# A change to a kernel

A Trainium2 kernel in raw Bass. Each change is traced through the code before it is run; then its result is given, and at the end why.

## The inputs

From the reference program:

~~~python
D_MODEL = 1024
BATCH = 1
SEQ = 256
DEPTH = 2
CHUNK = 64
PLE_DIM = 256
EPS = 1e-6
N_EVEN = (DEPTH + 1) // 2
N_ODD = DEPTH // 2
MIX_WIDTH = D_MODEL
A_HEADS = 8
A_HEAD_DIM = MIX_WIDTH // 2 // A_HEADS
A_WIDTH = A_HEADS * A_HEAD_DIM
GMLP_BLOCK = 128
B_WIDTH = MIX_WIDTH - A_WIDTH
CONV_W = 3
AB_IN = 2 * A_WIDTH + 3 * B_WIDTH
C_HEAD_DIM = 128
C_HEADS = D_MODEL // C_HEAD_DIM
C_WIDTH = C_HEADS * C_HEAD_DIM
D_FF = ((8 * D_MODEL // 3 + 127) // 128) * 128
N_EXPERTS = 8
TOP_K = 2
E_FF = 7 * D_MODEL // 2
kernel_name = "hybrid_gmlp_shortconv_hgrn2_moe_trunk"
_drawn_inputs = setup_inputs
def setup_inputs(seed: int = 0) -> dict:
    key = jax.random.key(seed)
    ks = iter(jax.random.split(key, 32))
    f32 = jnp.float32
    def nrm(shape, scale):
        return jax.random.normal(next(ks), shape, f32) * scale
    return {
        "x": nrm((BATCH, SEQ, D_MODEL), 1.0),
        "p": nrm((DEPTH, BATCH, SEQ, PLE_DIM), 1.0),
        "norm_g": 1.0 + nrm((DEPTH, 4, D_MODEL), 0.1),
        "w_in_ab": nrm((N_EVEN, D_MODEL, AB_IN), D_MODEL ** -0.5),
        "a_ln_g": 1.0 + nrm((N_EVEN, A_WIDTH), 0.1),
        "a_ln_b": nrm((N_EVEN, A_WIDTH), 0.1),
        "a_ws": nrm((N_EVEN, A_HEADS, GMLP_BLOCK, GMLP_BLOCK), GMLP_BLOCK ** -0.5),
        "a_bs": 1.0 + nrm((N_EVEN, A_HEADS, GMLP_BLOCK), 0.1),
        "b_conv": nrm((N_EVEN, CONV_W, B_WIDTH), CONV_W ** -0.5),
        "w_out_ab": nrm((N_EVEN, MIX_WIDTH, D_MODEL), MIX_WIDTH ** -0.5),
        "ffn_w_gu": nrm((N_EVEN, D_MODEL, 2 * D_FF), D_MODEL ** -0.5),
        "ffn_w_down": nrm((N_EVEN, D_FF, D_MODEL), D_FF ** -0.5),
        "w_in_c": nrm((N_ODD, D_MODEL, 4 * C_WIDTH), D_MODEL ** -0.5),
        "lb_param": nrm((DEPTH, C_WIDTH), 0.5),
        "c_onorm_g": 1.0 + nrm((N_ODD, C_WIDTH), 0.1),
        "w_out_c": nrm((N_ODD, C_WIDTH, D_MODEL), C_WIDTH ** -0.5),
        "w_router": nrm((N_ODD, D_MODEL, N_EXPERTS), D_MODEL ** -0.5),
        "b_router": nrm((N_ODD, N_EXPERTS), 0.01),
        "e_w_gu": nrm((N_ODD, N_EXPERTS, D_MODEL, 2 * E_FF), D_MODEL ** -0.5),
        "e_w_down": nrm((N_ODD, N_EXPERTS, E_FF, D_MODEL), E_FF ** -0.5),
        "ple_w_proj": nrm((DEPTH, PLE_DIM, D_MODEL), PLE_DIM ** -0.5),
        "ple_w_gate": nrm((DEPTH, D_MODEL, D_MODEL), D_MODEL ** -0.5),
    }
def setup_inputs(seed=0):
    import zlib
    import numpy as np
    out = dict(_drawn_inputs(seed))
    spreads = {}
    factors = {}
    for name, (base, spread) in spreads.items():
        noise = np.random.default_rng([zlib.crc32(name.encode()), seed]).standard_normal(out[name].shape)
        drawn = base * np.exp(spread * noise) if base else spread * noise
        out[name] = __import__('jax').numpy.asarray(drawn.astype(out[name].dtype))
    for name, factor in factors.items():
        out[name] = (out[name] * factor).astype(out[name].dtype)
    return out
~~~

## The kernel

This version passes the check below. Parts that the changes do not touch are left out, as marked.

~~~python
from contextlib import ExitStack
import concourse.bass as bass
from concourse import mybir
ALU = mybir.AluOpType
ACT = mybir.ActivationFunctionType
AXX = mybir.AxisListType.X
F32 = mybir.dt.float32
F32R = mybir.dt.float32r
BF16 = mybir.dt.bfloat16
I32 = mybir.dt.int32
U8 = mybir.dt.uint8
P = 128
RING = 6
# ... lines 14 to 16 left out
N = 512
EPS = 1e-6
V_N00, V_N02, V_N10, V_N12, V_LB0, V_LB1, V_ABS, V_CONV, V_ON, V_COLS = 0, 8, 16, 24, 32, 40, 48, 56, 68, 76
def trunk(nc, x_d, pT_d, columns_d, norm_g, w_in_ab, a_ln_g, a_ln_b, wsT_d, w_out_ab, ffn_w_gu,
# ... lines 21 to 26 left out
    FF = ffn_w_down.shape[1]
    FB = FF // 256
    E = e_w_down.shape[1]
    EF = e_w_down.shape[2]
    EU = EF // N
    ITEM = 6 * EU
    CAP = 96
    MAIN = 4 * CAP
    XTRA = T * P * 2 // (CAP + 1)
    assert 3 * CAP >= T * P
    ITEMS = E + XTRA
# ... lines 38 to 43 left out
    G_PLE0 = G_FFN + 3 * FB
    G_INC = G_PLE0 + 5
    G_OUTC = G_INC + 16
    G_MOE = G_OUTC + 4
    assert G_MOE % RING == 0 and ITEM % RING == 0 and G_MOE % RAW == 0
    with ExitStack() as ctx:
# ... lines 50 to 54 left out
        w_hi = sb("w_hi", [P, RING, GW], F32R)
        w_lo = sb("w_lo", [P, RING, GW], F32R)
# ... lines 57 to 63 left out
        he = sb("he", [P, MAIN])
        SC = sb("SC", [P, 9 * 1024 + 8])
        ident = sb("ident", [P, P])
        ident16 = sb("ident16", [P, P], BF16)
        ones = sb("ones", [P, P], BF16)
        before = sb("before", [P, P], BF16)
# ... lines 70 to 73 left out
        junk = sb("junk", [P, T * D], BF16)
# ... lines 75 to 86 left out
        PS = ctx.enter_context(nc.psum_tensor("PS", [P, 8, N], F32))
# ... lines 88 to 103 left out
        PAIRS = (FB - 3) // 2 - 1
# ... lines 105 to 109 left out
        hh = junk[:, :].bitcast(F32)[:, N:2 * N]
        selT = junk[:, :].bitcast(F32).rearrange("p (t n) -> p t n", t=T)[:, :, MAIN:N]
# ... lines 112 to 152 left out
        raw_full = [(sem(f"raw_full{i}a"), sem(f"raw_full{i}b")) for i in range(RING)]
        hi_done, lo_done, used = sem("hi_done"), sem("lo_done"), sem("used")
# ... lines 155 to 173 left out
        silu_done, h_ready, cur_step = sem("silu_done"), sem("h_ready"), sem("cur_step")
        hT_psum, hT_act, hT_ready = sem("hT_psum"), sem("hT_act"), sem("hT_ready")
# ... lines 176 to 200 left out
        def raw_slot(g):
            return g % RAW if g < G_MOE else g % RING
# ... lines 203 to 205 left out
        def raw_count(g, turns):
            if g < G_MOE:
                return turns * (16 * RING // RAW) + 16 * (g // RAW + 1)
            return turns * 16 + 16 * ((g - G_MOE) // RING + 1 + (G_MOE // RAW if g % RING < RAW else 0))
# ... lines 210 to 233 left out
        def _(sp):
            def load(g, src, turns=0, first=False):
                back = RAW if g < G_MOE or first else RING
                for s in range(2):
                    part = slice(s * HW, (s + 1) * HW)
                    if g >= RAW:
                        free = lo_done if g < G_MOE or first else used
                        sp.wait_ge(free, turns * 2 * RING + (2 * (g - back) + s + 1))
# ... lines 242 to 261 left out
            with sp.Fori(0, (FB - 1) // 2) as it:
# ... lines 263 to 265 left out
            load_down(G_PLE0 - 1, FB - 1)
# ... lines 267 to 283 left out
            def unit_gu(g, e, u, turns, first=False):
                for q in range(4):
                    if first and q == RAW:
                        sp.wait_ge(o_ready, T)
                    src = e_w_gu[bass.ds(e, 1), bass.ds(u * 4 + q, 1), :, :]
                    load(g + q, src.rearrange("e g p n -> p (e g n)"), turns, first and q < RAW)
            def unit_down(g, e, u, turns):
                for j in range(2):
                    for s in range(2):
                        src = dn[bass.ds(e, 1), bass.ds(u * (N * D) + (2 * j + s) * P * D, P * D)]
                        sp.wait_ge(used, turns * 2 * RING + (2 * (g + j - RING) + s + 1))
                        sp.dma_start(raw_part(g + j, s), src.rearrange("e (p m) -> p (e m)", p=P)).then_inc(
                            raw_full[raw_slot(g + j)][s], 16)
            def load_item(i, e, following):
                with sp.Fori(0, EU - 1) as u:
                    unit_gu(G_MOE + 4, e, u + 1, i * EU + u)
                    unit_down(G_MOE + 8, e, u, i * EU + u)
                if following is not None:
                    unit_gu(G_MOE + ITEM - 2, following, 0, i * EU)
                    unit_down(G_MOE + ITEM + 2, e, EU - 1, i * EU)
                else:
                    unit_down(G_MOE + ITEM - 2, e, EU - 1, i * EU)
                    load_proj(1, G_MOE + ITEM, i * EU)
# ... lines 307 to 311 left out
            last_item = sp.value_load(itab[0:1, 0:1], min_val=E - 1, max_val=ITEMS - 1)
            with sp.If(last_item > E - 1):
                with sp.Fori(E - 1, last_item) as i:
# ... lines 315 to 317 left out
            e = sp.value_load(itab[0:1, bass.ds(last_item - (E - 2), 1)], min_val=0, max_val=E - 1)
            load_item(last_item, e, None)
            load_gate(1, G_MOE + 1, last_item * EU + EU)
# ... lines 321 to 327 left out
        def _(pool):
# ... lines 329 to 333 left out
            step(pool.memset(ident[:, :], 0.0))
            step(pool.affine_select(out=ident[:, :], in_=ident[:, :], compare_op=ALU.not_equal, fill=1.0, base=0,
# ... lines 336 to 403 left out
            last_item = pool.value_load(itab[0:1, 0:1], min_val=E - 1, max_val=ITEMS - 1)
            with pool.Fori(1, last_item) as i:
                fetch_rows(i)
                write_rows(i)
            write_rows(last_item)
            pool.wait_ge(rows_written, last_item * 16 + 16)
            pool.wait_ge(gat_done, last_item * 2 + 4)
# ... lines 411 to 413 left out
            pool.wait_ge(used, last_item * (EU * 2 * RING) + (2 * (G_MOE + ITEM - 4)))
# ... lines 415 to 419 left out
        def _(pe):
            def split_matmul(out, a_hi, a_lo, b_hi, b_lo, start, stop):
                pe.matmul(out, a_hi, b_hi, start=start, stop=False, skip_group_check=True)
                pe.matmul(out, a_lo, b_hi, start=False, stop=False, skip_group_check=True)
                return pe.matmul(out, a_hi, b_lo, start=False, stop=stop, skip_group_check=True)
            banks_of = ((0, 1), (2, 3), (4, 5), (6, 7), (4, 6), (5, 7), (4, 1), (5, 2))
            OUT, OUT_FINAL = 4, 6
            def part(g, s, t, pair, h, first, last):
                for j in (2 * s, 2 * s + 1):
                    r = slice(j * N, (j + 1) * N)
                    tok = slice(t * P, (t + 1) * P)
                    m = split_matmul(PS[:, banks_of[pair][t], :], xT_hi[:, HK * h + j, tok], xT_lo[:, HK * h + j, tok],
                                     w_hi[:, g % RING, r], w_lo[:, g % RING, r],
                                     first and j == 0, last and j == HK - 1)
                return m
            def half_granule(g, pair, h, first, last, turns=0):
                for s in range(2):
                    pe.wait_ge(lo_done, turns * 2 * RING + (2 * g + s + 1))
                    for t in range(T):
                        m = part(g, s, t, pair, h, first, last)
                    m.then_inc(used, 1)
            def seg(g, pair, h, t, first, last, ready=None, closing=False, turns=0):
                if ready is not None:
                    pe.wait_ge(xT_ready, 2 * (ready + t) + h + 1)
                for s in range(2):
                    if t == 0:
                        pe.wait_ge(lo_done, turns * 2 * RING + (2 * g + s + 1))
                    m = part(g, s, t, pair, h, first, last)
                    if t == T - 1:
                        m.then_inc(used, 1)
# ... lines 450 to 452 left out
            def tile_by_tile(granules, ready, turn=(), closing=False, turns=0):
                for t in range(T):
                    for g, pair, h, first, last in granules:
                        if g == granules[-1][0] and t < len(turn):
                            turn[t]()
                        seg(g, pair, h, t, first, last, ready, closing and last, turns)
            def turn_half(src, t, b, final=False):
                for j in range(HK):
                    kt = HK * b + j
                    m = pe.transpose(PS[:, tile_bank(t, final) + b, j * P:(j + 1) * P], src[:, t, kt * P:(kt + 1) * P],
                                     ident[:, :])
# ... lines 464 to 472 left out
            def warm(n):
                for _ in range(n):
                    pe.matmul(PS[:, 2, :], zeros[:, 0:P], zeros[:, :], start=True, stop=True, skip_group_check=True)
            def hold(n, bank):
                for _ in range(n):
                    pe.matmul(PS[:, bank, :], zeros[:, 0:P], zeros[:, :], start=False, stop=True, skip_group_check=True)
# ... lines 479 to 490 left out
            for k in range(HK):
                for t in range(T):
                    c = (k % 2) * SEQ + t * P
                    m = pe.transpose(PS[:, 2 + k // 2, c:c + P], xb[:, t, k * P:(k + 1) * P], ident[:, :])
# ... lines 495 to 498 left out
            for k in range(HK):
                for t in range(T):
                    c = (k % 2) * SEQ + t * P
                    m = pe.transpose(PS[:, 4 + k // 2, c:c + P], bg[:, t, k * P:(k + 1) * P], ident[:, :])
# ... lines 503 to 507 left out
            for h in range(AH):
                o = PS[:, 2 + h // 4, (h % 4) * P:(h % 4 + 1) * P].rearrange("p (t d) -> p t d", t=T)
                m = pe.matmul(o, wsT[:, h, :], vc[:, :, h * AD:(h + 1) * AD], start=True, stop=True,
                              skip_group_check=True)
# ... lines 512 to 516 left out
            for k in range(HK):
                for t in range(T):
                    c = (k % 2) * SEQ + t * P
                    m = pe.transpose(PS[:, k // 2, c:c + P], ya[:, t, k * P:(k + 1) * P], ident[:, :])
# ... lines 521 to 532 left out
            def ffn_turn(n, b):
                pe.wait_ge(h_ready, n)
                hv = hh.rearrange("p (t q r) -> p t r q", t=T, r=2)
                for r in range(2):
                    for t in range(T):
                        c = (r * T + t) * P
                        m = pe.transpose(PS[:, 2 * (b % 2), c:c + P], hv[:, t, r, :], ident[:, :])
                m.then_inc(hT_psum, 1)
            def down_part(g, r, c, t, start, stop, turned=hT_views):
                w = slice(r * D + c * N, r * D + (c + 1) * N)
                return split_matmul(PS[:, 4 + 2 * t + c, :], turned[0][:, r * T + t, :], turned[1][:, r * T + t, :],
                                    w_hi[:, g % RING, w], w_lo[:, g % RING, w], start, stop)
            def down_half(g, r, turns=0, first=False):
                pe.wait_ge(lo_done, turns * 2 * RING + (2 * g + r + 1))
                for c in range(2):
                    for t in range(T):
                        m = down_part(g, r, c, t, first and r == 0, False)
                m.then_inc(used, 1)
            def ffn_down(g, n, turns=0, first=False):
                pe.wait_ge(hT_ready, n)
                for r in range(2):
                    down_half(g, r, turns, first)
            def ffn_last(g, n):
                pe.wait_ge(hT_ready, n)
                pe.wait_ge(lo_done, 2 * g + 2)
                for t in range(T):
                    for c in range(2):
                        for r in range(2):
                            m = down_part(g, r, c, t, False, r == 1, hT_last)
                            if t == T - 1 and c == 1:
                                m.then_inc(used, 1)
# ... lines 564 to 591 left out
            pe.wait_ge(hT_ready, FB - 1)
            down_half(G_FFN + 13, 0, PAIRS)
            ffn_turn(FB, 4)
            down_half(G_FFN + 13, 1, PAIRS)
            ffn_last(G_PLE0 - 1, FB)
            def proj_half(layer, g, kk, turns=0, counts=(1, 1)):
                pe.wait_ge(lo_done, turns * 2 * RING + (2 * g + kk + 1))
                for c in range(2):
                    for t in range(T):
                        a_hi, a_lo = (v[:, kk * T + t, :] for v in pT_split[layer])
                        w = slice(kk * D + c * N, kk * D + (c + 1) * N)
                        m = split_matmul(PS[:, embed_banks[layer][2 * c + t], :], a_hi, a_lo,
                                         w_hi[:, g % RING, w], w_lo[:, g % RING, w], kk == 0, kk == 1)
                if counts[kk]:
                    m.then_inc(used, counts[kk])
# ... lines 607 to 620 left out
            def proj_part(n, s):
# ... lines 622 to 625 left out
                m.then_inc(used, 1)
            def proj_quarter(n, s, t):
# ... lines 628 to 631 left out
                if t == T - 1:
                    m.then_inc(used, 1)
            def turn_heads(src, signal):
                for hd in range(HEADS):
                    for t in range(T):
                        c = (hd % 2) * SEQ + t * P
                        m = pe.transpose(PS[:, 4 + hd // 2, c:c + P], src[:, t, hd * P:(hd + 1) * P], ident[:, :])
                    if hd % 2:
                        m.then_inc(signal, 1)
            def level(n):
                pe.wait_ge(qk_ready, n + 1)
                for hd in range(HEADS):
                    for t in range(T):
                        if n == 0:
                            for a in range(0, P, 32):
                                c = (hd * T + t) * 32
                                strip = slice(t * P + a, t * P + a + 32)
                                m = pe.matmul(PS[a:a + 32, 4, c:c + 32], kT[:, hd, strip], qT[:, hd, strip],
                                              start=True, stop=True, skip_group_check=True)
                        elif n == 7:
                            c = (hd % 4 * T + t) * (P // 2)
                            half = slice(t * P, t * P + P // 2)
                            m = pe.matmul(PS[0:P // 2, level_bank(7) + hd // 4, c:c + P // 2], kT[:, hd, half],
                                          qT[:, hd, t * P + P // 2:(t + 1) * P], start=True, stop=True,
                                          skip_group_check=True)
                        elif n == 6:
                            for m_ in range(2):
                                a = m_ * (P // 2)
                                c = (hd % 4 * T + t) * (P // 2) + m_ * 32
                                m = pe.matmul(PS[a:a + 32, level_bank(6) + hd // 4, c:c + 32],
                                              kT[:, hd, t * P + a:t * P + a + 32],
                                              qT[:, hd, t * P + a + 32:t * P + a + 64], start=True, stop=True,
                                              skip_group_check=True)
                        else:
                            w = 2 ** (n - 1)
                            for a in range(0, P, 32):
                                c = (hd % 4 * T + t) * (P // 2) + a // 2
                                strip = slice(t * P + a, t * P + a + 32)
                                m = pe.matmul(PS[a:a + 32, level_bank(n) + hd // 4, c:c + 16].rearrange(
# ... lines 671 to 673 left out
                                              start=True, stop=True, skip_group_check=True)
# ... lines 675 to 711 left out
            def weigh_values(t):
                pe.wait_ge(attn_ready, t + 1)
                for hd in range(HEADS):
                    o = PS[:, o_bank(t) + hd // 4, (hd % 4) * P:(hd % 4 + 1) * P]
                    m = pe.matmul(o, attn[:, hd, t, :], iv[:, t, hd * HD:(hd + 1) * HD], start=True, stop=(t == 0),
                                  skip_group_check=True)
                    if t == 1:
                        m = pe.matmul(o, attx[:, hd, :], iv[:, 0, hd * HD:(hd + 1) * HD], start=False, stop=True,
                                      skip_group_check=True)
# ... lines 721 to 725 left out
            for hd in range(HEADS):
                m = pe.matmul(PS[:, 6 + hd // 4, (hd % 4) * P:(hd % 4 + 1) * P], kT[:, hd, 0:P], qT[:, hd, P:SEQ],
                              start=True, stop=True, skip_group_check=True)
# ... lines 729 to 742 left out
            for t in range(T):
# ... lines 744 to 747 left out
                for k in range(KT):
# ... lines 749 to 752 left out
                    m = pe.matmul(PS[:, 0, t * E:(t + 1) * E], x_cols[:, t, k, :], wr[:, k, :],
                                  start=(k == 0), stop=(k == KT - 1), skip_group_check=True)
# ... lines 755 to 758 left out
            pe.matmul(PS[:, 1, 0:E], before[:, :], chosen[:, 0, :], start=True, stop=True, skip_group_check=True)
            pe.matmul(PS[:, 1, E:2 * E], before[:, :], chosen[:, 1, :], start=True, stop=False, skip_group_check=True)
            pe.matmul(PS[:, 1, E:2 * E], ones[:, :], chosen[:, 0, :], start=False, stop=True,
                      skip_group_check=True).then_inc(cnt_done, 1)
            pe.matmul(PS[:, 4, 0:E], ones[:, :], chosen[:, 0, :], start=True, stop=False, skip_group_check=True)
            pe.matmul(PS[:, 4, 0:E], ones[:, :], chosen[:, 1, :], start=False, stop=True,
                      skip_group_check=True).then_inc(total_done, 1)
            def gather(quarter):
                for k in (2 * quarter, 2 * quarter + 1):
                    for t in range(T):
                        m = pe.matmul(PS[:, GATHERED[quarter], (k % 2) * P:(k % 2) * P + CAP], xn[:, t, k * P:(k + 1) * P],
                                      sel[:, t, 0:CAP], start=(t == 0), stop=(t == T - 1), skip_group_check=True)
                m.then_inc(gat_done, 1)
            def turn_sel():
                for t in range(T):
                    m = pe.matmul(PS[0:CAP, 3, t * P:(t + 1) * P], sel16[:, t, 0:CAP], ident16[:, :], start=True, stop=True,
                                  skip_group_check=True)
                m.then_inc(tsel_psum, 1)
            def turn_xg(n):
                pe.wait_ge(x_rows, n * 16)
                for k in range(KT):
                    m = pe.transpose(PS[:, 6 + k // HK, (k % HK) * P:(k % HK) * P + CAP], xg_rows[0:CAP, k * P:(k + 1) * P],
                                     ident[0:CAP, 0:CAP])
                    if k % HK == HK - 1:
                        m.then_inc(gat_done, 1)
            def turn_rows():
                for t in range(T):
                    for a in range(2):
                        for c in range(0, CAP, 32):
                            m = pe.matmul(PS[c:c + 32, 3, 0:2], sel16[:, t, c:c + 32], pick[:, t, a, :],
                                          start=(t == 0 and a == 0), stop=(t == T - 1 and a == 1), skip_group_check=True)
                m.then_inc(rows_psum, 1)
            def strips(bank, tokens, w, start, stop):
                for k in range(CAP // 32):
                    pe.matmul(PS[CAP:P, bank, k * P:(k + 1) * P], tokens[k], w[:, MAIN:N], start=start and k == 0, stop=stop,
                              skip_group_check=True)
                    m = pe.matmul(PS[32 * k:32 * (k + 1), bank, 0:MAIN], tokens[k], w[:, 0:MAIN], start=start, stop=stop,
                                  skip_group_check=True)
                return m
            def landed(g, s, turns):
                pe.wait_ge(raw_full[raw_slot(g)][s], raw_count(g, turns))
            def unit_gu(g, turns, sides=(0, 1), quarters=False):
                for side in sides:
                    for k in range(KT):
                        h, j = k // HK, k % HK
                        if quarters and j % 2 == 0:
                            pe.wait_ge((xg_act, xg_ready)[j // 2], h + 1)
                        granule = g + 2 * side + h
                        if j % 2 == 0:
                            landed(granule, j // 2, turns)
                        m = strips(side, [xe[:, k, c:c + 32] for c in range(0, CAP, 32)],
# ... lines 810 to 822 stand in the diff
                    tokens = [he[:, b * P + a:b * P + a + 32] for a in range(0, CAP, 32)]
                else:
                    tokens = [he[:, k * P + CAP:(k + 1) * P] for k in range(3)]
                return strips(4 + c, tokens, raw_part(g + j, r)[:, c * N:(c + 1) * N], start, stop)
            def unit_down(g, n, turns, first=False):
                pe.wait_ge(hT_ready, n)
                for j in range(2):
                    for r in range(2):
                        landed(g + j, r, turns)
                        for c in range(2):
                            m = down_round(g, j, r, c, first and j == 0 and r == 0, True)
                        m.then_inc(used, 1)
            def last_down(g, n, turns):
                pe.wait_ge(hT_ready, n)
                for j, r, c in ((0, 0, 0), (0, 0, 1), (0, 1, 0), (0, 1, 1), (1, 0, 0), (1, 1, 0), (1, 0, 1), (1, 1, 1)):
                    if c == 0:
                        landed(g + j, r, turns)
                    m = down_round(g, j, r, c, False, j == 1 and r == 1)
                    if c == 1:
                        m.then_inc(used, 1)
                    elif j == 1 and r == 1:
                        m.then_inc(y_half, 1)
            def item(i, last, first=False):
# ... lines 846 to 871 stand in the diff
                    pe.wait_ge(selT_ready, 1)
                    last_down(G_MOE + ITEM - 2, i * EU + (FB + EU), i * EU)
            warm(3)
            pe.wait_ge(xn_ready, T)
            pe.wait_ge(sel_ready, 1)
            for quarter in range(4):
                gather(quarter)
            unit_gu(G_MOE, 0, (0,), True)
            pe.wait_ge(sel_ready, 2)
            turn_rows()
            unit_gu(G_MOE, 0, (1,))
            item(0, False, True)
            pe.wait_ge(table_ready, 1)
            last_item = pe.value_load(itab[0:1, 0:1], min_val=E - 1, max_val=ITEMS - 1)
            with pe.Fori(1, last_item) as i:
                item(i, False)
            item(last_item, True)
            def scatter(t, c):
                pe.matmul(PS[:, (4, 1)[t] + c, :], selT[0:CAP, t, :], ye[0:CAP, c * N:(c + 1) * N], start=True, stop=True,
                          skip_group_check=True).then_inc(sc_done, 1)
            for c in range(2):
                pe.wait_ge(ye_act, c + 1)
                pe.wait_ge(ye_rest, c + 1)
                scatter(0, c)
            proj_half(1, G_MOE, 1, 0, (0, 2))
            for c in range(2):
                scatter(1, c)
            turn_x(4, 0, True)
# ... lines 900 to 906 left out
        def _(act):
            def hi(g, turns=0):
                for s in range(2):
                    part = slice(s * HW, (s + 1) * HW)
                    if g >= RING:
                        act.wait_ge(used, turns * 2 * RING + (2 * (g - RING) + s + 1))
                    act.wait_ge(raw_full[raw_slot(g)][s], raw_count(g, turns))
                    act.activation(w_hi[:, g % RING, part], raw_part(g, s), ACT.Copy).then_inc(hi_done, 1)
            def product(g, turns=0):
                act.wait_ge(used, turns * 2 * RING + 2 * g)
# ... lines 917 to 919 left out
            def xT_half(t, n, v, b, final=False):
                act.wait_ge(xT_psum, 2 * T * n + 2 * t + b + 1)
                if v is None:
                    act.activation(xT_hi[:, HK * b:HK * (b + 1), t * P:(t + 1) * P],
                                   PS[:, tile_bank(t, final) + b, :].rearrange("p (k c) -> p k c", k=HK),
                                   ACT.Copy).then_inc(xT_act, 1)
                    return
                for j in range(HK):
                    kt, src = HK * b + j, PS[:, tile_bank(t, final) + b, j * P:(j + 1) * P]
                    m = act.activation(xT_hi[:, kt, t * P:(t + 1) * P], src, ACT.Copy,
# ... lines 930 to 953 left out
            act.activation(sg[:, 0:1], ones[:, 0:1], ACT.Copy)
# ... lines 955 to 962 left out
            for k in range(KT):
                m = act.activation(wr[:, k, :], wr[:, k, :], ACT.Copy, scale=vcol[:, V_N12 + k:V_N12 + k + 1])
# ... lines 965 to 972 left out
            by_tile(xb, PS[:, 2:4, :], ACT.Copy, 0, xb_ready)
            his(9, 12)
            product(G_AB + 8)
            by_tile(bg, PS[:, 6:8, :], ACT.Copy, 0, bg_ready)
            act.wait_ge(cT_psum, 1)
            act.activation(cT[:, :, 2:SEQ + 2], PS[:, 2:4, :].rearrange("p b (k s) -> p (b k) s", k=2),
                           ACT.Copy).then_inc(cT_ready, 1)
# ... lines 980 to 982 left out
            act.activation(xT_hi[:, HK:KT, :], ybT, ACT.Copy).then_inc(yb_act, 1)
# ... lines 984 to 987 left out
            act.activation(xT_hi[:, 0:HK, :], PS[:, 0:2, :].rearrange("p b (k s) -> p (b k) s", k=2),
                           ACT.Copy).then_inc(ya_act, 1)
# ... lines 990 to 1007 left out
            def hT(n, b):
                act.wait_ge(hT_psum, n)
                act.activation(hT_hi[:, :], PS[:, b, :], ACT.Copy).then_inc(hT_act, 1)
# ... lines 1011 to 1037 left out
            hT(FB - 1, 2)
            ffn_block(1, PAIRS)
            act.wait_ge(hT_psum, FB)
            act.activation(hT_last[0], PS[:, 0, :].rearrange("p (k c) -> p k c", k=HK), ACT.Copy).then_inc(hT_act, 1)
            def pT(n):
                act.wait_ge(p_full, 16 * n)
                act.activation(pT_split[n - 1][0], pT_in.rearrange("p (k c) -> p k c", c=P), ACT.Copy).then_inc(pT_act, 1)
# ... lines 1045 to 1074 left out
            by_tile(f_nat[:, :, 0:N], PS[:, 0:2, :], ACT.Copy, 2, f_evac)
            his(59, 61)
            product(G_INC + 4)
            by_tile(f_nat[:, :, N:D], PS[:, 2:4, :], ACT.Copy, 2, f_evac)
            his(61, 62)
            product(G_INC + 6)
            by_tile(q_nat[:, :, 0:N], PS[:, 0:2, :], ACT.Copy, 2, q_evac)
# ... lines 1082 to 1087 left out
            by_tile(q_nat[:, :, N:D], PS[:, 2:4, :], ACT.Copy, 2, q_evac)
# ... lines 1089 to 1095 left out
            by_tile(iv[:, :, 0:N], PS[:, 0:2, :], ACT.Copy, 2, i_evac)
            hi(67)
            product(G_INC + 12)
            by_tile(iv[:, :, N:D], PS[:, 2:4, :], ACT.Copy, 2, i_evac)
            act.wait_ge(at_done, 6)
            act.wait_ge(met, 1)
            for a in range(0, P, 32):
                c = a // 2
                m = act.activation(attn[a:a + 16, :, :, a + 16:a + 32].rearrange("p h t n -> p (h t) n"),
                                   PS[a:a + 16, level_bank(5):level_bank(5) + 2, :].rearrange(
                                       "p b (g n) -> p (b g) n", n=P // 2)[:, :, c:c + 16], ACT.Copy)
# ... lines 1107 to 1109 left out
            for a in range(0, P, P // 2):
                c = a // 2
                act.activation(attn[a:a + 32, :, :, a + 32:a + 64].rearrange("p h t n -> p (h t) n"),
                               PS[a:a + 32, level_bank(6):level_bank(6) + 2, :].rearrange(
                                   "p b (g n) -> p (b g) n", n=P // 2)[:, :, c:c + 32], ACT.Copy)
            act.wait_ge(at_done, 8)
            act.activation(attn[0:P // 2, :, :, P // 2:P].rearrange("p h t n -> p (h t) n"),
                           PS[0:P // 2, level_bank(7):level_bank(7) + 2, :].rearrange("p b (g n) -> p (b g) n", n=P // 2),
                           ACT.Copy).then_inc(attn_ready, 1)
# ... lines 1119 to 1138 left out
            def x_columns(t):
                act.wait_ge(xT_psum, 2 * T * 5 + 2 * t + 2)
                act.activation(x_cols[:, t, HK:KT, :],
                               PS[:, tile_bank(t, False) + 1, :].rearrange("p (k c) -> p k c", k=HK), ACT.Copy).then_inc(columns_by_act, 1)
            def scale_x(t):
                act.wait_ge(rstd_ready, 3 * T + t + 1)
                act.activation(xn[:, t, :], x[:, t, :], ACT.Copy, scale=rstd(3, t)).then_inc(xn_ready, 1)
            for c in range(2):
                act.wait_ge(y_half, Y_OUTC + c + 1)
                square_psum(0, c)
            square_half(0, 0)
            square_half(0, 1)
            x_columns(0)
            for c in range(2):
                product(G_OUTC + 2 + 2 * c)
                square_psum(1, c)
            scale_x(0)
            square_half(1, 0)
            square_half(1, 1)
            x_columns(1)
            scale_x(1)
            for quarter in (0, 2):
                act.wait_ge(gat_done, quarter + 1)
                for k in (2 * quarter, 2 * quarter + 1):
                    m = act.activation(xe[:, k, :], PS[:, GATHERED[quarter], (k % 2) * P:(k % 2) * P + CAP], ACT.Copy,
                                       scale=vcol[:, V_N12 + k:V_N12 + k + 1])
                m.then_inc(xg_act, 1)
            act.wait_ge(lg_max, 1)
            act.activation(rt[:, 2 * E:4 * E], rt[:, 4 * E:6 * E], ACT.Exp).then_inc(lg_exp, 1)
            def xg(n):
                act.wait_ge(gat_done, n * 2 + 1)
                for k in range(HK):
                    m = act.activation(xe[:, k, :], PS[:, 6, k * P:k * P + CAP], ACT.Copy,
                                       scale=vcol[:, V_N12 + k:V_N12 + k + 1])
# ... lines 1173 to 1181 stand in the diff
                    act.wait_ge(raw_full[j][s], raw_count(G_MOE + j, turns))
                    act.activation(w_hi[:, j, part], raw_part(G_MOE + j, s), ACT.Copy).then_inc(hi_done, 1)
            act.activation(wr[:, 0, 0:1], ones[:, 0:1], ACT.Silu)
            def output(g, turns):
                product(g, turns)
                halves = yo.rearrange("p (c n) -> p c n", c=2)
                act.activation(halves[0:CAP, :, 0:MAIN], PS[0:CAP, 4:6, 0:MAIN], ACT.Copy)
                for k in range(3):
                    m = act.activation(halves[32 * k:32 * (k + 1), :, MAIN:N], PS[CAP:P, 4:6, k * P:(k + 1) * P], ACT.Copy)
                m.then_inc(y_evac, 1)
            def item(i, last, first=False):
                product(G_MOE + 2, i * EU)
                unit_silu()
                if not first:
# ... lines 1196 to 1202 stand in the diff
                                   ACT.Copy).then_inc(selT_ready, 1)
                def unit(u, end):
                    product(G_MOE + 8, i * EU + u)
                    unit_silu()
                    if last and end is None:
                        pT(2)
                        hi_tail(0, i * EU + EU)
                    if end:
# ... lines 1211 to 1217 stand in the diff
                    act.wait_ge(rank_ready, 1)
                    act.wait_ge(y_loaded, 32)
                    for t in range(T):
                        act.activation(acc[:, t, :], acc[:, t, :], ACT.Copy, scale=by_rank[:, 0, t:t + 1]).then_inc(acc_scaled, 1)
                unit(EU - 2, None if last else True)
            item(0, False, True)
            act.wait_ge(table_ready, 1)
            last_item = act.value_load(itab[0:1, 0:1], min_val=E - 1, max_val=ITEMS - 1)
            with act.Fori(1, last_item) as i:
                item(i, False)
            item(last_item, True)
            ended = last_item * EU + EU
            for j in (1, 2, 3):
                hi_tail(j, ended)
            act.wait_ge(lo_done, 2 * G_MOE + 2)
            for c in range(2):
                if c == 0:
                    act.wait_ge(y_half, Y_MOE + 1)
                else:
                    product(G_MOE, ended)
                act.activation(ye[0:CAP, c * N:c * N + MAIN], PS[0:CAP, 4 + c, 0:MAIN], ACT.Copy).then_inc(ye_act, 1)
            def square_acc(t):
                for c in range(2):
                    act.wait_ge(acc_done, T + 2 * t + c + 1)
                    square_y(t, c, acc[:, t, c * N:(c + 1) * N])
            square_acc(0)
            hi_tail(4, ended)
# ... lines 1245 to 1257 left out
        def _(dve):
# ... lines 1259 to 1267 left out
            def lo_half(g, s, turns=0):
                part = slice(s * HW, (s + 1) * HW)
                dve.wait_ge(hi_done, turns * 2 * RING + (2 * g + s + 1))
                dve.tensor_tensor(w_lo[:, g % RING, part], raw_part(g, s), w_hi[:, g % RING, part].bitcast(F32),
# ... lines 1272 to 1314 left out
            def xT_half(t, n, v, b, final=False):
                dve.wait_ge(xT_act, 2 * T * (5 if final else n) + 2 * t + b + 1)
                if v is None:
# ... lines 1318 to 1358 left out
            emit(dve.tensor_copy(ident16[:, :], ident[:, :]))
# ... lines 1360 to 1380 left out
            dve.wait_ge(used, 2 * (G_AB + 6))
# ... lines 1382 to 1436 left out
            for c in range(2):
                dve.wait_ge(used, 2 * (G_OUT + 3 + c))
# ... lines 1439 to 1447 left out
            def hidden(n, b):
                dve.wait_ge(silu_done, n)
                for t in range(T):
                    cols = slice(t * 256, (t + 1) * 256)
                    m = dve.scalar_tensor_tensor(out=hh[:, cols], in0=PS[:, 2 * (b % 2) + t, 256:512], scalar=rstd(1, t),
                                                 in1=sg[:, cols], op0=ALU.mult, op1=ALU.mult)
                m.then_inc(h_ready, 1)
            def hT(n, b):
                dve.wait_ge(hT_act, n)
                dve.tensor_tensor(hT_lo[:, :], PS[:, b, :], hT_hi[:, :].bitcast(F32), ALU.subtract).then_inc(hT_ready, 1)
# ... lines 1458 to 1478 left out
            hT(FB - 1, 2)
            ffn_block(1, PAIRS)
            dve.wait_ge(hT_act, FB)
            dve.tensor_tensor(hT_last[1], PS[:, 0, :].rearrange("p (k c) -> p k c", k=HK), hT_last[0].bitcast(F32),
                              ALU.subtract).then_inc(hT_ready, 1)
# ... lines 1484 to 1504 left out
            dve.wait_ge(used, 2 * G_PLE0)
# ... lines 1506 to 1547 left out
            def meet_diagonal():
                for a in range(0, P, 32):
                    square = ident[a:a + 32, a:a + 32].unsqueeze(1).broadcast_to([32, T * HEADS, 32])
# ... lines 1551 to 1629 left out
            for c in range(2):
                dve.wait_ge(used, 2 * (G_OUTC + 2 + 2 * c))
# ... lines 1632 to 1678 left out
                                          vcol[:, V_N12 + k:V_N12 + k + 1], None, ALU.mult)
                m.then_inc(xg_ready, 1)
            emit(dve.tensor_copy(tab[0][:, :, 1:E + 1], slot.rearrange(tE, t=T)))
            emit(dve.memset(pick[:, :, 1, 1:2], 0.0))
            emit(dve.tensor_copy(pick[:, :, 0, 1:2], marks[:, 1:1 + T].unsqueeze(2)))
            rows, row_ranks = row[:, :, 1:E + 1], row_rank[:, :, 1:E + 1]
            emit(dve.tensor_scalar(row_ranks, rank.rearrange(tE, t=T), -2.0, float(SEQ), ALU.add, ALU.mult))
            step(dve.scalar_tensor_tensor(out=rows, in0=slot.rearrange(tE, t=T), scalar=-1.0,
                                          in1=marks[:, 1:1 + T].unsqueeze(2).broadcast_to([P, T, E]),
                                          op0=ALU.mult, op1=ALU.add))
            def select(col):
                dve.tensor_copy(pick[:, :, 0, 0:1], row[:, :, bass.ds(col, 1)])
                dve.tensor_copy(pick[:, :, 1, 0:1], row_rank[:, :, bass.ds(col, 1)])
                dve.tensor_copy(cur[:, 0, :].unsqueeze(2), tab[0][:, :, bass.ds(col, 1)]).then_inc(cur_step, 1)
            def compare():
                for t in range(T):
                    m = dve.tensor_scalar(sel16[:, t, 0:CAP], iota_c[:, 0:CAP], cur[:, 0, t:t + 1], None, ALU.is_equal)
                m.then_inc(sel_ready, 1)
            def xg(n):
                dve.wait_ge(gat_done, n * 2 + 2)
                for j in range(HK):
                    k = HK + j
                    m = dve.tensor_scalar(xe[:, k, :], PS[:, 7, j * P:j * P + CAP], vcol[:, V_N12 + k:V_N12 + k + 1], None,
                                          ALU.mult)
                m.then_inc(go_dve, 1)
            select(1)
            dve.wait_ge(cur_step, 1)
# ... lines 1706 to 1712 stand in the diff
                    dve.wait_ge(hi_done, 2 * (G_MOE + j) + s + 1)
                    dve.tensor_tensor(w_lo[:, j, part], raw_part(G_MOE + j, s), w_hi[:, j, part].bitcast(F32),
                                      ALU.subtract).then_inc(lo_done, 1)
            def tables():
                dve.wait_ge(lg_exp, 1)
                step(dve.tensor_tensor(ex, ex, chosen, ALU.mult))
                step(dve.tensor_reduce(mx, ex.rearrange(tE, t=T), AXX, ALU.add))
                step(dve.reciprocal(mx, mx))
                step(dve.tensor_tensor(gates.rearrange(tE, t=T), ex.rearrange(tE, t=T), mx.unsqueeze(2).broadcast_to([P, T, E]),
                                       ALU.mult))
                step(dve.tensor_copy(tab[1][:, :, 1:E + 1], gates.rearrange(tE, t=T)))
                head = rt[:, 368:368 + 2 + XTRA]
                whiches = [rt[:, a:a + XTRA * E].rearrange("p (j e) -> p j e", j=XTRA) for a in (192, 128)]
                which = whiches[0]
                named = moved_at[:, 0:XTRA * E].rearrange("p (j e) -> p j e", j=XTRA)
                moved = moved_at[:, 0:XTRA * T * E].rearrange("p (j t e) -> p j t e", j=XTRA, t=T)
                ordinal = [rt[:, 112 + k * XTRA:112 + (k + 1) * XTRA] for k in range(2)]
                every = [P, XTRA, T, E]
                for k in range(2):
                    step(dve.tensor_tensor(pair, later, by_col(overs[k]), ALU.mult))
                    step(dve.tensor_reduce(places[k], pair, AXX, ALU.add))
                    step(dve.tensor_reduce(head[:, k:k + 1], overs[k], AXX, ALU.add))
                step(dve.tensor_scalar(places[1], places[1], head[:, 0:1], None, ALU.add))
                step(dve.tensor_scalar(head[:, 0:1], head[:, 0:1], head[:, 1:2], float(E - 1), ALU.add, ALU.add))
                emit(dve.memset(head[:, 1:2], float(E - 1)))
                for k in range(2):
                    step(dve.tensor_tensor(whiches[k], places[k].unsqueeze(1).broadcast_to([P, XTRA, E]),
# ... lines 1740 to 1760 left out
            def rank_gates(last_item):
                dve.wait_ge(rows_psum, last_item + 1)
                dve.wait_ge(dst_ready, last_item + 1)
                emit(dve.tensor_copy(cur[:, 0, :].unsqueeze(2), tab[1][:, :, bass.ds(last_item + 1, 1)]))
# ... lines 1765 to 1768 left out
                dve.sem_inc(rank_ready, 1)
            def add_rows():
                for t in range(T):
                    dve.wait_ge(acc_scaled, t + 1)
                    dve.scalar_tensor_tensor(out=acc[:, t, :], in0=xn[:, t, :], scalar=by_rank[:, 1, t:t + 1],
                                             in1=acc[:, t, :], op0=ALU.mult, op1=ALU.add).then_inc(acc_done, 1)
                dve.wait_ge(acc_done, T)
            def next_rows(i):
                dve.wait_ge(rows_psum, i + 1)
                dve.wait_ge(dst_ready, i + 1)
                dve.tensor_scalar(held[0:CAP, :], PS[0:CAP, 3, 0:1], marks[0:CAP, 3:4], None, ALU.add).then_inc(rows_held, 1)
                select(i + 2)
                dve.wait_ge(cur_step, i + 2)
                compare()
            def item(i, last):
                if not last:
                    dve.wait_ge(rows_psum, i + 2)
                    dve.tensor_copy(origin[0:CAP, :], PS[0:CAP, 3, 1:2]).then_inc(src_ready, 1)
                def unit(u, end):
                    unit_hidden(i * EU + u + (FB + 2))
                    if last and end is None:
                        pT(2)
                        lo_tail(0)
                    if end:
                        xg(i + 2)
                    else:
                        dve.sem_inc(go_dve, 1)
                    if end:
# ... lines 1797 to 1802 stand in the diff
                    unit(u, False)
                if last:
                    add_rows()
                unit(EU - 2, None if last else True)
# ... lines 1807 to 1822 stand in the diff
                lo_tail(j)
            dve.wait_ge(lo_done, 2 * G_MOE + 2)
            for c in range(2):
                if c == 0:
                    dve.wait_ge(y_half, Y_MOE + 1)
                else:
                    dve.wait_ge(used, ended * 2 * RING + 2 * G_MOE)
                for k in range(3):
                    m = dve.tensor_copy(ye[32 * k:32 * (k + 1), c * N + MAIN:(c + 1) * N], PS[CAP:P, 4 + c, k * P:(k + 1) * P])
                m.then_inc(ye_rest, 1)
            def add_acc(t):
                for c in range(2):
                    dve.wait_ge(sc_done, 2 * t + c + 1)
                    part = acc[:, t, c * N:(c + 1) * N]
                    dve.scalar_tensor_tensor(out=part, in0=PS[:, (4, 1)[t] + c, :], scalar=cur[:, 0, t:t + 1], in1=part,
                                             op0=ALU.mult, op1=ALU.add).then_inc(acc_done, 1)
            def weigh_acc(t):
                for c in range(2):
                    dve.wait_ge(acc_done, T + 2 * t + c + 1)
                    weigh_y(t, c, 5, acc[:, t, c * N:(c + 1) * N])
            add_acc(0)
            weigh_acc(0)
            stats_y(3, 0)
            add_y(4, 0)
            add_acc(1)
            xT(0, 6, None, True)
            weigh_acc(1)
            stats_y(3, 1)
# ... lines 1851 to 1897 left out
~~~

## The check

Each version is built for the chip and then run in the instruction-level simulator with its race detector on. The run must end, and the outputs must be finite and agree with the reference within bounds. A version can fail by a data race, a semaphore race, a deadlock, NaN or inf, wrong values, a read of memory that it has not written, or a refusal by the build. The simulator fills memory that was never written with NaN and refuses most reads of bytes that still belong to an earlier tile.

## Change 1, to the kernel above

~~~diff
--- before.py
+++ after.py
@@ -810,13 +810,6 @@
                                    raw_part(granule, j // 2)[:, j % 2 * N:(j % 2 + 1) * N], k == 0, k == KT - 1)
                         if j % 2:
                             m.then_inc(used, 1)
-            def unit_turn(n):
-                pe.wait_ge(h_ready, n)
-                for b in range(3):
-                    for a in range(0, P, 32):
-                        m = pe.matmul(PS[a:a + 32, 2, b * P:(b + 1) * P], hh[:, b * P + a:b * P + a + 32], ident[:, :],
-                                      start=True, stop=True, skip_group_check=True)
-                m.then_inc(hT_psum, 1)
             def down_round(g, j, r, c, start, stop):
                 b = 2 * j + r
                 if b < 3:
@@ -846,26 +839,27 @@
                 if first:
                     pe.wait_ge(silu_done, FB + 1)
                     unit_gu(G_MOE + 4, 0, (0,))
-                    unit_turn(FB + 1)
                 else:
+                    pe.wait_ge(h_ready, i * EU + (FB + 1))
                     unit_gu(G_MOE + 4, i * EU, (0,))
                 if last:
                     turn_sel()
                 else:
                     pe.wait_ge(sel_ready, i + 3)
                     turn_rows()
+                if first:
+                    pe.wait_ge(h_ready, FB + 1)
                 unit_gu(G_MOE + 4, i * EU, (1,))
                 pe.wait_ge(y_evac, i + 1)
                 unit_down(G_MOE + 8, i * EU + (FB + 1), i * EU, True)
-                unit_turn(i * EU + (FB + 2))
                 if not last:
                     turn_xg(i + 1)
                 with pe.Fori(1, EU - 1 if last else EU) as u:
                     pe.wait_ge(go_act, i * EU + u)
                     pe.wait_ge(go_dve, i * EU + u)
+                    pe.wait_ge(h_ready, i * EU + u + (FB + 1))
                     unit_gu(G_MOE + 4, i * EU + u)
                     unit_down(G_MOE + 8, i * EU + u + (FB + 1), i * EU + u)
-                    unit_turn(i * EU + u + (FB + 2))
                 if last:
                     pe.wait_ge(pT_ready, 2)
                     proj_half(1, G_MOE, 0, 0, (0, 2))
@@ -1173,9 +1167,6 @@
                 m.then_inc(go_act, 1)
             def unit_silu():
                 act.activation(sg[:, 0:MAIN], PS[:, 0, 0:MAIN], ACT.Silu).then_inc(silu_done, 1)
-            def unit_hT(n):
-                act.wait_ge(hT_psum, n)
-                act.activation(he[:, :], PS[:, 2, 0:MAIN], ACT.Copy).then_inc(hT_ready, 1)
             def hi_tail(j, turns):
                 for s in range(2):
                     part = slice(s * HW, (s + 1) * HW)
@@ -1196,7 +1187,6 @@
                     act.sem_inc(go_act, 1)
                     act.wait_ge(rows_written, i * 16)
                 output(G_MOE + 4, i * EU)
-                unit_hT(i * EU + (FB + 1))
                 if last:
                     act.wait_ge(tsel_psum, 1)
                     act.activation(selT[0:CAP, :, :], PS[0:CAP, 3, 0:T * P].rearrange("p (t c) -> p t c", t=T),
@@ -1211,7 +1201,6 @@
                         xg(i + 2)
                     else:
                         act.sem_inc(go_act, 1)
-                    unit_hT(i * EU + u + (FB + 2))
                 with act.Fori(0, EU - 2) as u:
                     unit(u, False)
                 if last:
@@ -1706,7 +1695,17 @@
             compare()
             def unit_hidden(n):
                 dve.wait_ge(silu_done, n)
+                dve.wait_ge(hT_ready, n - 1)
                 dve.tensor_tensor(hh[:, 0:MAIN], sg[:, 0:MAIN], PS[:, 1, 0:MAIN], ALU.mult).then_inc(h_ready, 1)
+            def unit_turn(n, finished=None):
+                dve.wait_ge(h_ready, n)
+                if finished is not None:
+                    dve.wait_ge(used, finished)
+                for to in range(0, P, 32):
+                    for of in range(0, P, 32):
+                        m = dve.transpose(he[to:to + 32, :].rearrange("p (b c) -> p b c", c=P)[:, :, of:of + 32],
+                                          hh[of:of + 32, 0:MAIN].rearrange("p (b c) -> p b c", c=P)[:, :, to:to + 32])
+                m.then_inc(hT_ready, 1)
             def lo_tail(j):
                 for s in range(2):
                     part = slice(s * HW, (s + 1) * HW)
@@ -1797,6 +1796,7 @@
                         dve.wait_ge(rows_held, i + 1)
                         dve.wait_ge(rows_written, i * 16 + 16)
                         dve.tensor_copy(dst[0:CAP, :], held[0:CAP, :]).then_inc(dst_ready, 1)
+                    unit_turn(i * EU + u + (FB + 2), (i * EU + u) * (2 * RING) + 2 * (G_MOE + 10))
                 if last:
                     rank_gates(i)
                 with dve.Fori(0, EU - 2) as u:
@@ -1807,16 +1807,21 @@
                 if not last:
                     unit_hidden(i * EU + EU + (FB + 1))
                     dve.sem_inc(go_dve, 1)
+            def last_turn(i):
+                unit_turn(i * EU + (FB + 1), (i * EU - 1) * (2 * RING) + 2 * (G_MOE + 10))
             dve.wait_ge(used, 2 * (G_MOE + 4))
             unit_hidden(FB + 1)
             next_rows(0)
+            unit_turn(FB + 1)
             tables()
             item(0, False)
             dve.wait_ge(table_ready, 1)
             last_item = dve.value_load(itab[0:1, 0:1], min_val=E - 1, max_val=ITEMS - 1)
             with dve.Fori(1, last_item) as i:
                 next_rows(i)
+                last_turn(i)
                 item(i, False)
+            last_turn(last_item)
             item(last_item, True)
             ended = last_item * EU + EU
             for j in (1, 2, 3):
~~~

### Trace

1. Hunks in order.
- PE: `unit_turn` removed (wait on `h_ready`, 12 matmuls `hh` → `PS[:, 2]`, increment of `hT_psum`).
- PE `item`: three `unit_turn` calls removed; `h_ready` waits added before `unit_gu` side 0 (not first), side 1 (first) and in the `Fori` body. Banks 0, 1.
- ACT: `unit_hT` removed (wait on `hT_psum`, copy bank 2 → `he`, increment of `hT_ready`) with its two calls.
- DVE: `unit_hidden` gains `wait_ge(hT_ready, n - 1)`; new `unit_turn`, 16 `dve.transpose` from `hh` to `he`, waits on `h_ready` and `used`, increments `hT_ready`.
- DVE `unit`: `unit_turn` at the end; new `last_turn`; calls at the top level.

2. Constants. FF = 2816, FB = 11; EF = 3584, EU = 7, ITEM = 42; CAP = 96, MAIN = 384; 2·RING = 12. Write U = 2·G_MOE.

3. Is the layout of `he` unchanged? The old matmul gave `PS[a+m, 2, b*128+n] = hh[n, b*128+a+m]`, so `he[p, b*128+n] = hh[n, b*128+p]`. The new one takes the `[32, 3, 32]` view `hh[of+r, b*128+to+c]` into `he[to+c, b*128+of+r]`, with `to`, `of` in 0, 32, 64, 96: the same map, all 128 × 384 elements covered once. The Trainium skill, "VectorE: DVE Perf Modes", states that the DVE transposes independent 32×32 blocks into SBUF, which fits three blocks per instruction. Both operands are fp32 SBUF with one input, start on a quadrant boundary, and take partitions from dim 0. How the builder treats a 3-D transpose operand with different start quadrants is not printed.

4. `used` by hand. The prologue `unit_gu(G_MOE, 0, ...)` gives 4 per side (k = 1, 3, 5, 7): U+8. Each following unit gives 8 (gu) + 4 (down). With turns τ = 7i+u, side 0 ends at U+8+12τ+4, side 1 at U+12τ+16, `unit_down` at U+12τ+20. ACT's `product(G_MOE + 8, τ)` waits U+12τ+16, in agreement.

5. Does the DVE write `he` while PE still reads it? `unit_down(.., n = τ+12, τ)` reads turn τ+12. The next writer is `unit_turn(τ+13, 12τ + 2*(G_MOE+10))`, waiting U+12τ+20: exactly the last increment of that `unit_down`. τ = 0: 20; τ = 3: 56; τ = 5: 80. For `last_turn(i)`: n = 7i+12, finished (7i−1)·12+U+20; i = 1 gives n = 19, U+92, the end of `unit_down` with τ = 6, n = 18. The Trainium skill, "PSUM — Partial Sum Buffer", states that matmuls complete in program order, so the increment on the last one covers earlier reads. `unit_turn(FB + 1)` is the first printed write of `he` and needs no `finished`.

6. `hT_ready` sequence. FFN leaves it at 11 (`dve.wait_ge(hT_act, FB)` then the subtract). DVE order: turn 12; item 0 units u = 0..4 in the `Fori`, then u = 5: turns 13..18; the tail `unit_hidden(i*EU + EU + FB + 1)` = 19; `last_turn(1)` = 19; item 1: 20..25. For the last item L: `last_turn` 7L+12, units to 7L+18, and `last_down` waits `i*EU + FB + EU` = 7L+18. Every increment in this phase comes from the DVE, in order, so each count names one turn.

7. `hh` on one engine. Read after write: `unit_turn` waits `h_ready ≥ n`, the increment of the `tensor_tensor`. Write after read: `unit_hidden(n)` waits `hT_ready ≥ n-1`; n = 12 needs 11, n = 13 needs 12, n = 19 needs 18, n = 20 needs 19, each issued earlier on the queue. The increment sits on the sixteenth transpose; the PSUM page gives the VectorE queue as strict FIFO. The 16 destinations are disjoint.

8. Banks 0 and 1 after the removed PE wait. `unit_turn` used to hold PE until `h_ready`. For τ = 0, side 0 follows `silu_done ≥ 12` (bank 0 read done), side 1 follows the new `h_ready ≥ 12` (bank 1 read done). For i ≥ 1 the wait is 7i+12, the hidden of τ = 7i−1 (i = 1: 19). In the loop u = 1 waits 13, the hidden of τ = 0; u = 6 waits 18. Each hidden waited `silu_done ≥ n`, so bank 0 is covered too.

9. `sg`: silu n+1 overwrites it after `product`, which follows gu matmuls issued behind `h_ready ≥ n`. For n+1 = 13: `used ≥ U+16` is side 1, behind `h_ready ≥ 12`. Ordered through PE.

10. Removed ACT wait on `hT_psum`: what followed it? After `output`, ACT writes `selT` in the last item. `selT` is fp32 columns 384..511 and 1408..1535 of `junk`; `hh[:, 0:MAIN]` is columns 512..895, disjoint. The other followers are `product`, with its own wait, and in the last item the `acc` scaling, behind `rank_ready` and `y_loaded`, and after it `hi_tail`, behind `raw_full`. Bank 2 is unused in the items now; `scatter(1, 1)` writes it behind `ye_act`, `ye_rest` as before. `turn_xg(i + 1)` lost the `h_ready` wait ahead of it. It writes banks 6, 7, read by `xg` for the previous fetch; those reads incremented `go_act`, `go_dve`, which PE awaited at u = 6 of item i−1 (counts 7(i−1)+6, given by `unit(5, True)`). For i = 0 the `GATHERED` banks are left out; their readers are behind `xg_act`, `xg_ready`, awaited in the prologue.

11. Deadlock? Start: DVE hidden 12, `next_rows(0)` needs `rows_psum ≥ 1` (prologue `turn_rows`) and `dst_ready ≥ 1`, whose first increment is left out, at an unchanged position. Then turn 12, `tables()`, wait `rows_psum ≥ 2`; PE gives it after `sel_ready ≥ 3` from `compare`. PE `unit_down` 12 finds `hT_ready` 12. Unit u: hidden τ+13 needs gu τ; `go_dve` is incremented before the turn; the turn needs down τ, which needs turn τ+12, earlier. PE at u+1 runs gu, then waits on that turn. Unit 5: `xg(i+2)` needs `gat_done ≥ 2i+6` from `turn_xg(i+1)`, early; `rows_written ≥ 16i+16` was already waited there, and it depends on `output` after down τ = 7i−1. Item boundary: PE u = 6 gu → hidden 19 → down 18 (turn 18 done) → `next_rows(1)` → `last_turn(1)` needs U+92, given → PE passes `sel_ready ≥ 4`. Last item: `lo_tail(0)` needs `hi_tail(0)`, issued on ACT after silu 7L+18; turn 7L+18 follows, needing down τ = 7L+5, which needs turn 7L+17 only. PE's `proj_half` needs `pT_ready` and `lo_done` from before that turn. No cycle forms.

12. Semaphore races on `used`: only PE increments it, and the new waits hit exact counts. `go_dve` keeps its increments and order.

13. Weighing. Counts agree, the layout matches, fp32 values are copied exactly. The riskiest new access is the DVE write of `he` against PE's reads in `unit_down`, closed by `dve.wait_ge(used, finished)`; next is the overwrite of bank 1, closed by the new `h_ready` waits. The remaining risk is the builder's handling of the 3-D cross-quadrant transpose. The version is expected to pass.

Verdict before the run: it passes the check (chance of passing: 66 in 100).

### Result

The version passed the check.

## Why change 1 passed

A near version failed with a data race:

~~~text
RaceCondition: Single-core race (core 0)
WRITE(junk) without proper synchronization with prior op READ(junk) which is DVE instruction #533, but this WRITE is only synchronized with DVE instructions through #532.
Prior Instruction I-7290 : DVE StreamTranspose wait:S[used]>=R[DVE_tmp_7287] out=[dt.float32@he_set:[[384, 32], [128, 3], [1, 32]]] in=[dt.float32@junk_set+512:[[1024, 32], [128, 3], [1, 32]]] 
Current Instruction I-7282 : DVE TensorTensor wait:S[silu_done]>=R[DVE_tmp_7279] out=[dt.float32@junk_set+512:[[1024, 128], [1, 384]]] in=[dt.float32@junk_set:[[1024, 128], [1, 384]], dt.float32@PS_set+512:[[4096, 128], [1, 384]]] op=AluOpType.mult  update:S[h_ready]++1
~~~

From that version to this one:

~~~diff
--- before.py
+++ after.py
@@ -1696,4 +1696,5 @@
             def unit_hidden(n):
                 dve.wait_ge(silu_done, n)
+                dve.wait_ge(hT_ready, n - 1)
                 dve.tensor_tensor(hh[:, 0:MAIN], sg[:, 0:MAIN], PS[:, 1, 0:MAIN], ALU.mult).then_inc(h_ready, 1)
             def unit_turn(n, finished=None):
~~~

Moving the transpose of `hh` onto the DVE puts its reader and its next writer on one engine. `unit_hidden` writes `hh[:, 0:MAIN]`, the sixteen `dve.transpose` of `unit_turn` read it, and the next `unit_hidden` overwrites it.

In the kernel before the change the reader was PE. The next write waited on `silu_done`, which followed `used` increments of matmuls issued after PE's `unit_turn`. The change removes that chain. `dve.wait_ge(hT_ready, n - 1)` replaces it: hidden 13 waits for 12, given by the last transpose of turn 12.

The near version lacks only that line. Its message names the pair: the StreamTranspose I-7290 reading `junk_set+512` into `he_set`, and the TensorTensor I-7282 writing `junk_set+512`, waiting on `silu_done` alone. `hh` starts at fp32 column N = 512. The write is synchronized through #532, and the read is #533; I-7290 carries the `used` wait, so it is likely the first transpose of the previous turn.

The deciding rule comes from the message: the checker does not take DVE queue order as ordering a write after an earlier read. The Trainium skill, "VectorE: DVE Perf Modes", measures stale data only for a same-engine read after write; it says that the next op waits for the pipe to drain, but also that a next op that is not held starts earlier, so it does not settle this write after read on the chip. The near version on a chip: not run.

The trace in hindsight. Step 7 decided it: it named the write after read on `hh` and closed it with `dve.wait_ge(hT_ready, n - 1)`, the line the near version lacks. Step 10 has one false number: `junk` holds 1024 fp32 columns per partition (the message shows a row step of 1024), so `selT` is columns 384..511 and 896..1023, not 1408..1535; it is still disjoint from columns 512..895, so that step's conclusion stands. The other counts hold when recounted. Step 13 ranked `he` and bank 1 as riskier than this pair, which is the one a run shows failing. The result settles the open doubt of steps 3 and 13: the builder accepts the 3-D transpose with different start quadrants, and the simulator's values agree; the chip is not run. Steps 6, 10 and 11 rested partly on left-out lines: the FFN count of `hT_ready`, the `GATHERED` banks, the `embed_banks` that `proj_half` writes in the last item, the first `dst_ready` increment and the `pT_ready` increments.

To carry over. When a change moves the reader of a reused buffer onto the engine that writes it, find the semaphore chain that used to hold the next write behind the read, and check that an explicit wait replaces it; this checker did not accept DVE queue order for that write after read.
